# A change to a kernel

A Trainium2 kernel in Tile. Each change is traced through the code before it is run; then its result is given, and at the end why.

## The inputs

From the reference program:

~~~python
D_MODEL = 1024
BATCH = 1
SEQ = 1024
DEPTH = 1
PLE_DIM = 256
D_RG = D_MODEL // 2
RG_BLOCKS = 8
RG_BLOCK = D_RG // RG_BLOCKS
CONV_WIDTH = 4
RG_C = 8.0
D_HG = D_MODEL // 2
HG_HEAD_DIM = 128
HG_HEADS = D_HG // HG_HEAD_DIM
HG_CHUNK = 64
D_MIX = D_RG + D_HG
D_IN = 2 * D_RG + 4 * D_HG
EPS = 1e-6
DEPTH_2 = 2
CHUNK = 64
Q_BLOCK = 128
N_A = DEPTH_2 // 2
N_B = DEPTH_2 - N_A
ALPHA = (2.0 * DEPTH_2) ** 0.25
BETA = (8.0 * DEPTH_2) ** -0.25
A_HEAD_DIM = 64
A_HEADS = D_MODEL // A_HEAD_DIM
LORA_W = 64
LORA_A = 64
LORA_G = 128
GN_EPS = 64e-5
B_HEAD_DIM = 64
B_HEADS = D_MODEL // (2 * B_HEAD_DIM)
SUBLN_EPS = 1e-5
REL_BUCKETS = 32
REL_MAX_DIST = 128
D_FF = 4 * D_MODEL
LN_EPS = 1e-5
_drawn_inputs = setup_inputs
def setup_inputs(seed=0):
    out = dict(first_inputs(seed))
    for name, value in second_inputs(seed + 1).items():
        if name != "x":
            out[name + "_2"] = value
    return out
def setup_inputs(seed=0):
    import zlib
    import numpy as np
    out = dict(_drawn_inputs(seed))
    spreads = {}
    factors = {'rg_ba': 8.0,
     'rg_bx': 7.06,
     'hg_lb': 8.0,
     'ple_norm_w': 3.186,
     'b_ple_gate': 3.121,
     'a_w1_2': 8.0,
     'a_w2_2': 8.0,
     'a_a0_2': 7.095,
     'a_k_k_2': 6.255,
     'a_k_a_2': 5.414,
     'a_lnx_g_2': 5.913,
     'a_lnx_b_2': 8.0,
     'b_subln_g_2': 5.21}
    for name, (base, spread) in spreads.items():
        noise = np.random.default_rng([zlib.crc32(name.encode()), seed]).standard_normal(out[name].shape)
        drawn = base * np.exp(spread * noise) if base else spread * noise
        out[name] = __import__('jax').numpy.asarray(drawn.astype(out[name].dtype))
    for name, factor in factors.items():
        out[name] = (out[name] * factor).astype(out[name].dtype)
    return out
~~~

## The kernel

This version passes the check below. Parts that the changes do not touch are left out, as marked.

~~~python
import math
from contextlib import ExitStack
import concourse.bass as bass
from concourse import mybir
F32 = mybir.dt.float32
F32R = mybir.dt.float32r
I32 = mybir.dt.int32
AF = mybir.ActivationFunctionType
ALU = mybir.AluOpType
AX = mybir.AxisListType
PSUM = bass.MemoryType.PSUM
DRAM = bass.MemoryType.DRAM
P = 128
T = 1024
D = 1024
H2 = 512
NT = T // P
NK = D // P
EPS = 1e-6
# ... lines 20 to 33 left out
    def tile(self, shape, dtype, tag, **kw):
        return self.pools.get(tag, self.pools.get(None)).tile(shape, dtype, tag=tag, **kw)
class Net:
    def __init__(self, tc, t, ctx):
        self.tc, self.nc, self.t, self.ctx = tc, tc.nc, t, ctx
        self.cp = self.pool(ctx, "const", 1, side="right")
        self.axb = None
        self.wcols = 1024
    def pool(self, ctx, name, bufs, side="left", space=None):
        kw = {} if space is None else {"space": space}
        if space is not DRAM:
            kw["reuse_waits"] = "tile"
        if space is None:
            kw["side"] = side
        return ctx.enter_context(self.tc.tile_pool(name=name, bufs=bufs, **kw))
# ... lines 49 to 74 left out
        hi = wp.tile([P, nk, n], F32R, tag="wh", name="wh")
        lo = wp.tile([P, nk, n], F32R, tag="wl", name="wl")
# ... lines 77 to 81 left out
                raw = wp.tile([P, kk, width], F32, tag="wr", name="wr", bufs=self.wraw)
# ... lines 83 to 87 left out
    def mm3(self, ps, wl, xr, ks, first=True, last=True):
        nc = self.nc
        n = len(ks)
        for i, k in enumerate(ks):
            ah, al = wl(k)
            bh, bl = xr(k)
            nc.tensor.matmul(out=ps, lhsT=ah, rhs=bh, start=first and i == 0, stop=False)
            nc.tensor.matmul(out=ps, lhsT=ah, rhs=bl, start=False, stop=False)
            nc.tensor.matmul(out=ps, lhsT=al, rhs=bh, start=False, stop=last and i == n - 1)
    def transp(self, out, in_):
        p = in_.shape[0]
        b = in_.base_partition() if callable(in_.base_partition) else in_.base_partition
        self.nc.tensor.transpose(out, in_, self.ident[b : b + p, b : b + p])
    def tok_to_feat(self, pp, src, put):
        for g in range(2):
            ps = pp.tile([P, 512], F32, tag="ax", name="psT", bufs=self.axb)
# ... lines 104 to 120 stand in the diff
        with ExitStack() as ctx:
            sp = self.pool(ctx, "vs", 1)
            pp = self.pool(ctx, "vp", 2, space=PSUM)
            for i, rows in enumerate((rows1, rows2)):
                r = sp.tile([P, P], F32, name=f"vr{i}")
                nr = sum(n for _, n in rows)
                o = 0
                for name, n in rows:
                    a = t[name]
                    fl = a.rearrange(" ".join("abcd"[: len(a.shape)]) + " -> (" + " ".join("abcd"[: len(a.shape)]) + ")")
                    nc.gpsimd.dma_start(out=r[o : o + n, :], in_=fl.rearrange("(r p) -> r p", p=P))
# ... lines 132 to 138 stand in the diff
                    self.vec[name] = v[:, o : o + n]
                    o += n
    def stage1(self, yh, yl):
        nc, t = self.nc, self.t
        with ExitStack() as ctx:
            up = self.pool(ctx, "u", 1)
            uh = up.tile([P, NK, T], F32R, name="uh")
            ul = up.tile([P, NK, T], F32R, name="ul")
            wp = self.pool(ctx, "w1", 2)
            self.wraw = 2
            pp = Tagged({k: self.pool(ctx, "ps1" + k, 4, space=PSUM) for k in ("mm", "ax")})
            with ExitStack() as c2:
                xp = self.pool(c2, "x1", 2)
                nw = self.rowvec(xp, t["norm_mix_w"][0], "nmw")
                for h in range(2):
# ... lines 154 to 163 left out
                    self.ts(ms, ssq, 1.0 / D, ALU.mult, EPS, ALU.add)
# ... lines 165 to 180 left out
            subs = []
            for u in units:
                for q, c in enumerate(colsof(u)):
                    subs.append((u, q, c))
            loaded = {}
            def load(i):
                if i < len(subs):
                    loaded[i] = self.unit(wp, t["w_in"][0], 0, NK, [subs[i][2]], P)
# ... lines 189 to 192 left out
            for i, (u, part, c) in enumerate(subs):
                wh, wl = loaded.pop(i)
                pss = []
                for h in range(2):
                    ps = pp.tile([P, 512], F32, tag="mm", name="psmm")
# ... lines 198 to 204 left out
                load(i + 3)
                if u[0] == "r":
                    if part == 0:
                        st = self.rg_x(wk, pp, u[1], pss)
                    else:
                        self.rg_g(wk, u[1], pss, st, yh, yl)
                elif part == 0:
                    st = self.gla_f(wk, pss)
                elif part == 1:
                    self.gla_q(wk, u[1], pss, st)
                elif part == 2:
                    self.gla_v(wk, pp, pss, st)
                else:
                    self.gla(wk, sm, pp, u[1], pss, st, yh, yl)
# ... lines 219 to 225 stand in the diff
        self.ts(z, lam, -1.0, ALU.mult)
        self.tt(z, lam, z, ALU.max)
        self.act(e, z, AF.Exp, scale=-1.0)
        self.ts(z, e, 2.0, ALU.add)
        nc.vector.reciprocal(out=z, in_=z)
        self.tt(z, z, e, ALU.mult)
        self.tt(e, z, z, ALU.mult)
        terms = [2.0 / (2 * i + 1) for i in range(10)]
        nc.vector.memset(p, terms[-1])
        for c in terms[-2::-1]:
            self.tt(p, p, e, ALU.mult)
            self.ts(p, p, c, ALU.add)
        self.tt(p, p, z, ALU.mult)
        self.ts(z, lam, -1.0, ALU.mult, 0.0, ALU.max)
        self.tt(p, p, z, ALU.add)
        self.sp8 = cp.tile([P, 4], F32, name="sp8")
        self.nsp8 = cp.tile([P, 4], F32, name="nsp8")
        self.ts(self.sp8, p, 8.0, ALU.mult)
        self.ts(self.nsp8, p, -8.0, ALU.mult)
        hl = self.vec["hg_lb"]
# ... lines 246 to 251 left out
        self.lb = cp.tile([P, 4], F32, name="lb")
        self.oml = cp.tile([P, 4], F32, name="oml")
# ... lines 254 to 267 left out
    def rg_x(self, wk, pp, j, pss):
        nc = self.nc
        cw, cb = self.vec["conv_w"], self.vec["conv_b"]
        prev_x = None
        st = []
        for h in range(2):
# ... lines 274 to 289 left out
            self.act(r, pr, AF.Sigmoid, bias=self.vec["rg_ba"][:, j : j + 1])
            g = wk.tile([P, 512], F32, tag="ke", name="gi", bufs=4)
            self.act(g, pi, AF.Sigmoid, bias=self.vec["rg_bx"][:, j : j + 1])
# ... lines 293 to 335 left out
    def gla_q(self, wk, hd, pss, st):
# ... lines 337 to 346 left out
        for h in range(2):
            s, ke, qe = st["s"][h], st["ke"][h], st["qe"][h]
            b = wk.tile([P, 512], F32, tag="tmp", name="b", bufs=3)
            nc.vector.tensor_tensor_scan(out=b, data0=self.scan, data1=s, initial=0.0, op0=ALU.mult, op1=ALU.add)
# ... lines 351 to 365 left out
    def gla(self, wk, sm, pp, hd, pss, st, yh, yl):
# ... lines 367 to 374 left out
        for h in range(2):
# ... lines 376 to 418 left out
            sq = wk.tile([P, 512], F32, tag="tmp", name="sq", bufs=3)
            self.act(sq, po, AF.Square)
            ss = sm.tile([P, 4], F32, name="gss")
            nc.vector.tensor_reduce(out=ss, in_=sq.rearrange("p (m n) -> p m n", m=4), axis=AX.X, op=ALU.add)
            self.ts(ss, ss, 1.0 / P, ALU.mult, EPS, ALU.add)
            rs = self.rsqrt(sm, ss, 4)
            self.tt(
                sq.rearrange("p (m n) -> p m n", m=4), po.rearrange("p (m n) -> p m n", m=4),
# ... lines 427 to 429 left out
            for m in range(4):
                self.transp(py[:, cols(m)], sq[:, cols(m)])
            self.stt(gs, py, self.vec["hg_norm_w"], gs, ALU.mult, ALU.mult)
            self.split(yh[:, 4 + hd, half(h)], yl[:, 4 + hd, half(h)], gs)
    def stage2(self, yh, yl, xf, x1d):
        nc, t = self.nc, self.t
        with ExitStack() as ctx:
# ... lines 437 to 439 left out
            ep = self.pool(ctx, "pt2", 1)
            xhi = self.pool(ctx, "x2hi", 1)
            wk = self.pool(ctx, "wk2", 2)
            pp = Tagged({k: self.pool(ctx, "ps2" + k, 4, space=PSUM) for k in ("mm", "ax")})
# ... lines 444 to 448 left out
            pt = ep.tile([P, 2, T], F32, name="pt")
# ... lines 450 to 458 left out
            for q in range(4):
                c = slice(256 * q, 256 * q + 256)
                wh, wl = self.unit(wp, t["w_out"][0], 0, NK, [256 * q], 256)
                for m in range(NT):
                    ps = pp.tile([P, 512], F32, tag="mm", name="psm")[:, :256]
# ... lines 464 to 473 left out
            for q in range(4):
# ... lines 475 to 480 left out
                for m in range(NT):
                    bank = pp.tile([P, 512], F32, tag="mm", name="psg")
                    ps, pq = bank[:, :256], bank[:, 256:]
# ... lines 484 to 506 left out
    def rms(self, wk, x, w, out=None):
# ... lines 508 to 511 left out
        self.ts(ss, ss, 1.0 / D, ALU.mult, EPS, ALU.add)
        rs = self.rsqrt(wk, ss, 1)
        self.stt(out, x, rs, w, ALU.mult, ALU.mult)
        return out
    def alloc3(self, ctx):
        p = self.pool(ctx, "c3", 1, side="right")
        self.sgh = p.tile([P, T], F32R, name="sgh")
        self.sgl = p.tile([P, T], F32R, name="sgl")
        self.pc = p.tile([P, NK, 16], F32, name="pc")
        self.bonus = p.tile([P, NT, 16], F32, name="bonus")
    def sigmoid(self, out, in_, bias=None):
        if bias is None:
            self.act(out, in_, AF.Tanh, scale=0.5)
        else:
            self.act(out, in_, AF.Tanh, scale=0.5, bias=bias)
        self.act(out, out, AF.Copy, scale=0.5, bias=0.5)
# ... lines 528 to 538 stand in the diff
            pp = Tagged({k: self.pool(ctx, f"ps3{k}", 4, space=PSUM) for k in ("ax", None)})
            mu = self.vec["a_mu_2"]
            cst = {}
            mu1 = lp.tile([P, 6 * NK], F32, name="mu1")
            self.ts(mu1, mu, -1.0, ALU.mult, 1.0, ALU.add)
            def consts():
                cst["rk"] = rk = lp.tile([P, NK, 2], F32, name="selrk")
                for f in range(NK):
                    self.ts(rk[:, f], self.sel2, self.vec["a_r_k_2"][:, f : f + 1], ALU.mult)
                cst["hv"] = hv = lp.tile([P, 4, NK], F32, name="hv")
                self.ts(hv[:, 0], self.vec["a_w0_2"], 0.5, ALU.mult)
# ... lines 550 to 560 stand in the diff
                nc.scalar.copy(out=b48, in_=raw.rearrange("h (f p) -> h f p", p=P))
                cst["w2"] = []
                for b, nm in enumerate(("a_w2_2", "a_a2_2")):
                    raw = wp.tile([P, D], F32, tag="wr", name="lraw", bufs=2)
                    for r in range(2):
                        nc.sync.dma_start(out=raw[64 * r : 64 * r + 64], in_=t[nm][0])
                    w = lp.tile([P, D], F32R, name=f"w2{b}")
                    l = slice(64 - 64 * b, 128 - 64 * b)
                    nc.scalar.copy(out=w, in_=raw)
                    self.tt(w[l], raw[l], w[l].bitcast(F32), ALU.subtract)
                    cst["w2"].append(w)
            def mix1(i, k, h, tag, bufs=None):
                c = 8 * i + k
                x = wk.tile([P, H2], F32, tag="wk", name="mx")
                self.act(x, xf[h][:, k, 0:H2], AF.Copy, scale=mu[:, c : c + 1])
                self.stt(x, xf[h][:, k, 1 : H2 + 1], mu1[:, c : c + 1], x, ALU.mult, ALU.add)
                mh = mp.tile([P, H2], F32R, tag=tag + "h", name=tag + "h", bufs=bufs)
                ml = mp.tile([P, H2], F32R, tag=tag + "l", name=tag + "l", bufs=bufs)
# ... lines 579 to 581 left out
                raw = wp.tile([P, NK, n], F32, tag="wr", name="lraw", bufs=2)
# ... lines 583 to 591 left out
            def lora1(ps, w, i, h, k, first, last):
                mx = mix1(i, k, h, "lm", 2)
                self.mm3(ps, lambda _: (w[0][:, k], w[1][:, k]), lambda _: mx, range(1), first, last)
            def steps_mix(i, h, dst):
                return [lambda k=k: dst.append(mix1(i, k, h, "m")) for k in range(NK)]
            def unit_v(nh, q):
                return self.unit(wp, t["a_w_v_2"][0], 2 * q * P, 2, [512 * nh], 512)
            def steps_v(h, xv, first=None):
                t0 = h * H2
                st = {"w": first}
                def step(nh, q):
                    if q == 0:
                        st["ps"] = [pp.tile([P, 512], F32, tag="ax", name="psv") for _ in range(4)]
                    ps = st["ps"]
                    wh, wl = st.pop("w", None) or unit_v(nh, q)
                    for m in range(4):
                        self.mm3(
                            ps[m],
                            lambda k: (xv[2 * q + k][0][:, cols(m)], xv[2 * q + k][1][:, cols(m)]),
                            lambda k: (wh[:, k], wl[:, k]), range(2), q == 0, q == 3,
                        )
                        if q == 3:
                            v = wk.tile([P, 512], F32, tag="wk", name="v")
                            v3 = v.rearrange("p (b j n) -> p b j n", b=2, n=64)
                            nc.scalar.copy(out=v3, in_=ps[m].rearrange("p (j b n) -> p b j n", b=2, n=64))
                            nc.sync.dma_start(
                                out=vd[t0 + m * P : t0 + m * P + P, :, 256 * nh : 256 * nh + 256],
                                in_=v.rearrange("p (b x) -> p b x", b=2),
                            )
                return [lambda nh=nh, q=q: step(nh, q) for nh in range(2) for q in range(4)]
            def dense(nm, f, x):
                wh, wl = self.unit(wp, t[nm][0], 0, NK, [f * P], P)
                p = pp.tile([P, 512], F32, tag="mm", name="psrk", bufs=3)
                self.mm3(p, lambda k: (wh[:, k], wl[:, k]), lambda k: x[k], range(NK))
                return p
            def steps_k(xk, ks, n16):
                st = {}
                def step(f):
                    if f == 0:
                        st["pn"] = pp.tile([P, 512], F32, tag="lo", name="pn", bufs=1)[:48]
                    pn = st["pn"]
                    p = dense("a_w_k_2", f, xk)
                    kr = kp.tile([P, 512], F32, tag="kr", name="kr")
# ... lines 635 to 641 stand in the diff
                        self.ts(s, pn, 1e-24, ALU.max)
                        self.newton(y, a, s)
                        yr = lp.tile([48, 512], F32R, tag="n16", name="n16")
                        nc.scalar.copy(out=yr, in_=y)
                        self.tt(yr[32:48], y[32:48], yr[32:48].bitcast(F32), ALU.subtract)
                        n16.append(yr)
                return [lambda f=f: step(f) for f in range(NK)]
            def steps_wa(h, out):
                st = {}
                def step(i, k):
                    if k == 0:
                        st["ps"] = pp.tile([P, 512], F32, tag="lo", name="psl", bufs=1)
                        st["w"] = lora_w(("a_w1_2", "a_a1_2")[i], 64)
                    ps = st["ps"]
                    lora1(ps, st["w"], (1, 4)[i], h, k, k == 0, k == NK - 1)
                    if k == NK - 1:
                        x = wk.tile([P, H2], F32, tag="wk", name="sx")
                        self.act(x, ps, (AF.Tanh, AF.Copy)[i])
                        xh = lp.tile([P, H2], F32R, tag=f"th{i}", name="th")
                        if i == 0:
                            out.append(lp.tile([P, H2], F32R, tag="tl", name="tl"))
                        out.append(xh)
                        r = slice(64 * i, 64 * i + 64)
                        nc.scalar.copy(out=xh, in_=x)
                        self.tt(out[0][r], x[r], xh[r].bitcast(F32), ALU.subtract)
                return [lambda i=i, k=k: step(i, k) for i in range(2) for k in range(NK)]
            def steps_g(h):
                st = {}
                def step(k):
                    if k == 0:
                        st["ps"] = pp.tile([P, 512], F32, tag="lo", name="psl", bufs=1)
                        st["w"] = lora_w("a_g1_2", 128)
                    lora1(st["ps"], st["w"], 5, h, k, k == 0, k == NK - 1)
                    if k == NK - 1:
                        g = wk.tile([P, H2], F32, tag="wk", name="g")
                        self.sigmoid(g, st["ps"])
                        self.split(self.sgh[:, half(h)], self.sgl[:, half(h)], g)
                return [lambda k=k: step(k) for k in range(NK)]
            def steps_r(h, xr, ks, n16, la):
                tail = []
                def step(f):
                    if f < NK:
                        ps = self.time_mix_pe(pp, f, n16[0], la, cst)
                        pr = dense("a_w_r_2", f, xr)
                    if len(tail) > 1 or f >= NK:
                        self.time_mix_bonus(pp, *tail.pop(0))
                    if f < NK:
                        tail.append(self.time_mix(wk, f, h, pr, ks[f], ps, cst, abd))
                return [lambda f=f: step(f) for f in range(NK + 2)]
            def weave(main, *sides):
                for i, s in enumerate(main):
                    for sd in sides:
                        for z in sd[len(sd) * i // len(main) : len(sd) * (i + 1) // len(main)]:
                            z()
                    s()
            xv = []
# ... lines 698 to 715 stand in the diff
    def newton(self, y, a, x):
        self.ts(y.bitcast(I32), x.bitcast(I32), -0.5, ALU.mult, MAGIC, ALU.add)
        for _ in range(3):
            self.tt(a, x, y, ALU.mult)
            self.stt(a, a, -0.5, y, ALU.mult, ALU.mult)
            self.stt(y, a, 1.5, y, ALU.add, ALU.mult)
    def time_mix_pe(self, pp, f, n16, la, cst):
        nc = self.nc
        tl = la[0]
        ps = []
        for b in range(2):
            r = slice(64 * b, 64 * b + 64)
            w = cst["w2"][b]
            p = pp.tile([P, 512], F32, tag="ax", name="psl2")
            nc.tensor.matmul(out=p, lhsT=w[:, cols(f)], rhs=la[1 + b], start=True, stop=False)
            nc.tensor.matmul(out=p, lhsT=w[r, cols(f)], rhs=tl[r], start=False, stop=True)
            ps.append(p)
        pn = pp.tile([P, 512], F32, tag="ax", name="pnb")
        nc.tensor.matmul(out=pn, lhsT=cst["b48"][:, f], rhs=n16, start=True, stop=True)
        return ps[0], ps[1], pn
    def time_mix(self, wk, f, h, pr, kr, ps, cst, abd):
        nc = self.nc
        pw, pa, pn = ps
        hv = cst["hv"]
        def tmp(name):
            return wk.tile([P, 512], F32, tag="wk", name=name)
# ... lines 742 to 749 left out
        self.stt(kk, kr, self.vec["a_k_k_2"][:, fc], pn, ALU.mult, ALU.mult)
# ... lines 751 to 753 left out
        nc.vector.tensor_tensor_scan(out=cs, data0=self.scan, data1=sg, initial=0.0, op0=ALU.mult, op1=ALU.add)
        pt = wk.tile([P, 8, 65], F32, tag="pt", name="pt", bufs=2)
# ... lines 756 to 769 left out
        self.tt(v3(pd), rr, kt, ALU.mult)
        for n, x in enumerate((art, bkt)):
            nc.sync.dma_start(out=abd[n, f * P : f * P + P, 8 * h : 8 * h + 8], in_=x)
        return f, h, pd, cst
    def time_mix_bonus(self, pp, f, h, pd, cst):
        nc = self.nc
        pb = pp.tile([P, 512], F32, tag="ax", name="pb")
        for m in range(4):
            nc.tensor.matmul(out=pb[:, 2 * m : 2 * m + 2], lhsT=pd[:, cols(m)], rhs=cst["rk"][:, f], start=True, stop=True)
        nc.scalar.copy(
            out=self.bonus[:, 4 * h : 4 * h + 4, 2 * f : 2 * f + 2], in_=pb[:, 0:8].rearrange("p (m n) -> p m n", n=2)
        )
    def stage3b(self, abd, vd, yod, wkv):
        nc, t = self.nc, self.t
# ... lines 784 to 791 stand in the diff
            lp = self.pool(ctx, "lnx", 1)
            pp = self.pool(ctx, "ps4", 2, space=PSUM)
            px = self.pool(ctx, "ps4x", 3, space=PSUM)
            def bank(name):
                return px.tile([P, 512], F32, tag="x", name=name)
            loads = {0: self.wkv_load(gp, 0, abd), 1: self.wkv_load(gp, 1, abd)}
            vs = {0: self.wkv_values(qp, 0, vd)}
            wkv.fetch(mp, 0)
            for z in wkv.merge(mp, bank, 0):
                z()
            preps = {0: {}}
            for z in self.wkv_prepare(bank, gp, 0, loads.pop(0), preps[0]):
                z()
            lg = self.rowvec(lp, t["a_lnx_g_2"][0], "lnxg")
            lb = self.rowvec(lp, t["a_lnx_b_2"][0], "lnxb")
            raw = ep.tile([P, D], F32, tag="e0", name="g2raw")
            nc.sync.dma_start(out=raw, in_=t["a_g2_2"][0])
            g2h = gn.tile([P, D], F32R, name="g2h")
            g2l = gn.tile([P, D], F32R, name="g2l")
            self.split(g2h, g2l, raw)
            S = qp.tile([P, 8, 64], F32, tag="S", name="S")
            nc.vector.memset(S, 0.0)
            zs = [[gn.tile([P, 8, 64], F32, name=f"z{i}{b}") for b in range(2)] for i in range(2)]
            for z in zs:
# ... lines 816 to 824 stand in the diff
                if c + 2 < NC:
                    loads[c + 2] = self.wkv_load(gp, c + 2, abd)
                prep = [None] * 4
                if c + 1 < NC:
                    vs[c + 1] = self.wkv_values(qp, c + 1, vd)
                    preps[c + 1] = {}
                    prep = self.wkv_prepare(bank, gp, c + 1, loads.pop(c + 1), preps[c + 1])
                mg = wkv.merge(mp, bank, c + 1) if c + 1 < NC else [None] * 2
                fill = [[prep[0], mg[0]], [prep[1]], [prep[2], prep[3], mg[1]]]
                if i == 1 and q + 2 < NC // GQ:
                    ahead = wkv.solve(q + 2, bank)
                if i in (1, 2) and q + 2 < NC // GQ:
                    fill[0] += [ahead["scores"][2 * i - 2]]
                    fill[1] += [ahead["scores"][2 * i - 1]]
                    if i == 2:
                        fill[1] += ahead["start"]
# ... lines 841 to 852 stand in the diff
                    y = ep.tile([P, D], F32, tag="e1", name="ey")
                S = self.wkv_chunk(qp, pp, c, c % 2, preps.pop(c), wkv.x[q][0][:, i], S, y, vs.pop(c), zs[c % 2], fill)
                if c % 2 == 1:
                    out = self.wkv_out(ep, qp, bank, c // 2, y, lg, lb, g2h, g2l, vd, yod)
                    late += [[out[0]], [out[1]]]
            for l in late:
                for z in l:
                    z()
    def wkv_load(self, gp, c, abd):
        nc = self.nc
        ars = tuple(gp.tile([P, 8, P], F32, tag=f"ar{b}", name="ar", bufs=3) for b in range(2))
        lo, hi = slice(0, 64), slice(64, 128)
        bk = gp.tile([P, 8, P], F32, tag="bk", name="bk")
        nc.gpsimd.memset(ars[0][hi], 0.0)
# ... lines 867 to 887 left out
    def wkv_prepare(self, bank, gp, c, load, out):
# ... lines 889 to 893 left out
        def gram(b, q):
# ... lines 895 to 899 left out
            ps = bank("pm1")
# ... lines 901 to 907 left out
        def turn(g):
# ... lines 909 to 912 left out
            pt = bank("pbt")
# ... lines 914 to 923 left out
    def wkv_chunk(self, qp, pp, c, i, prep, xt, S, y, vs, zs, fill):
# ... lines 925 to 928 left out
        def fills(k):
            for z in fill[k]:
# ... lines 931 to 976 left out
    def wkv_out(self, ep, qp, bank, m, y, lg, lb, g2h, g2l, vd, yod):
# ... lines 978 to 983 left out
        def stats():
            v = st["v"] = ep.tile([P, D], F32, tag="e0", name="ev")
# ... lines 986 to 1001 left out
            sq = ep.tile([P, D], F32, tag="e2", name="esq", bufs=1)
            self.act(sq, y, AF.Square)
            va = qp.tile([P, 16], F32, tag="va", name="va")
            nc.vector.tensor_reduce(out=va, in_=h3(sq), axis=AX.X, op=ALU.add)
            self.ts(va, va, 1.0 / 64, ALU.mult, GN_EPS, ALU.add)
            st["rs"] = self.rsqrt(qp, va, 16)
        def apply():
# ... lines 1009 to 1012 left out
            for g in range(2):
                ps = bank("pgate")
# ... lines 1015 to 1040 left out
    def tail(self, fx, wp, srcd, w, resd, ln1, w1, w2, ln2, outd, feats):
        nc = self.nc
        xh, xl = fx
        FC = 512
        NC = 4 * D // FC
        self.wraw = 2
        with ExitStack() as ctx:
            xlo = self.pool(ctx, "xlo", 1, side="right")
            hid = self.pool(ctx, "hidh", 5, side="right")
            xhi = self.pool(ctx, "xhi", 1, side="right")
# ... lines 1051 to 1067 left out
            def outer(m, q, us, nk, act, first):
# ... lines 1069 to 1071 left out
                if first:
# ... lines 1073 to 1116 left out
            for c in range(NC):
                if c + 1 < NC:
# ... lines 1119 to 1125 left out
            us = [self.unit(wp, w2, (NC - 1) * FC, 4, [256 * q], 256) for q in range(4)]
            for m in range(NT):
                for q in range(4):
                    down(NC - 1, m, q, us[q])
# ... lines 1130 to 1136 left out
    def attn_setup(self, ap, stripd):
# ... lines 1138 to 1146 left out
        with ExitStack() as ctx:
            sp = self.pool(ctx, "as", 1)
            pp = self.pool(ctx, "aps", 2, space=PSUM)
            lm = sp.tile([P, 256], F32, name="lm")
            nc.sync.dma_start(out=lm, in_=t["b_lam_2"][0].rearrange("a b -> (a b)").partition_broadcast(P))
            l3 = lm.rearrange("p (a b c) -> p a b c", a=2, b=2)
            pr = sp.tile([P, 2, 64], F32, name="lpr")
            self.tt(pr, l3[:, :, 0], l3[:, :, 1], ALU.mult)
            e = sp.tile([P, 2], F32, name="le")
# ... lines 1156 to 1159 left out
            oh = sp.tile([32, 384], F32, name="oh")
            nc.sync.dma_start(out=oh, in_=t["c_bucket"])
            rb = sp.tile([32, 8], F32, name="rb")
            nc.sync.dma_start(out=rb, in_=t["rel_bias_2"])
            far = sp.tile([32, 8], F32, name="far")
            nc.sync.dma_start(out=far, in_=t["rel_bias_2"][15].partition_broadcast(32))
            self.tt(rb, rb, far, ALU.subtract)
            for j in range(8):
                w = sp.tile([32, P], F32, tag="rbw", name="rbw", bufs=2)
# ... lines 1169 to 1171 left out
                s = sp.tile([P, 384], F32, tag="strip", name="strip", bufs=2)
# ... lines 1173 to 1175 left out
                bias = sp.tile([P, 256], F32, tag="bias", name="bias", bufs=2)
# ... lines 1177 to 1181 left out
        lo, hi = slice(0, 64), slice(64, 128)
# ... lines 1183 to 1194 left out
    def attention(self, c2, fx, wp, stripd, kqd, od):
        nc, t = self.nc, self.t
        xh, xl = fx
        with ExitStack() as ctx:
            vp = self.pool(ctx, "V", 1, side="right")
# ... lines 1200 to 1203 left out
            for src, d, sc in ((t["b_w_kv_2"], 0, 1.0), (t["b_w_q_2"][0], 2, 0.125)):
                for u in range(8):
                    wh, wl = self.unit(wp, src, 0, NK, [P * u], P)
                    for h in range(2):
                        ps = pp.tile([P, 512], F32, tag="mm", name="pskq")
# ... lines 1209 to 1218 left out
            kp = self.pool(ctx, "kst", 1, side="right")
            K = [(kp.tile([P, 16, 256], F32R, name="k0"), 0)]
            qps = [self.pool(ctx, "qst0", 1, side="right")]
            first = self.attn_block(qps[0], K, kqd, 0)
            for q in range(4):
                us = [self.unit(wp, t["b_w_kv_2"], H2 * n, 4, [D + 256 * q], 256) for n in range(2)]
                for m in range(NT):
                    ps = pp.tile([P, 512], F32, tag="mm", name="psv")[:, :256]
# ... lines 1227 to 1231 left out
            c2.close()
# ... lines 1233 to 1236 left out
            self.attn_blocks(ctx, V, K, qps, kqd, first, od)
    def attn_blocks(self, ctx, V, K, qps, kqd, first, od):
        nc = self.nc
        wk = self.pool(ctx, "wkq", 2)
        pp = self.pool(ctx, "psq", 2, space=PSUM)
        qs, Os, ss = {0: first}, {}, {}
        def scores(ps, qb, j, s):
# ... lines 1244 to 1262 left out
        def weights(qb, j):
# ... lines 1264 to 1267 left out
            if nk <= 512:
                ps = pp.tile([P, 2, 512], F32, tag="s", name="pss")
                pss = [ps[:, s, :nk] for s in range(2)]
                for s in range(2):
                    scores(ps[:, s], qb, j, s)
                nc.vector.tensor_reduce(out=mx, in_=ps[:, :, :nk], axis=AX.X, op=ALU.max, negate=True)
            else:
                pss = []
                for s in range(2):
                    ps = pp.tile([P, T], F32, tag="s", name="pss")[:, :nk]
                    scores(ps, qb, j, s)
# ... lines 1279 to 1290 left out
            pt = wk.tile([P, NT, P], F32, tag="pt", name="pt")
# ... lines 1292 to 1298 left out
        def values(qb, j, pt, r):
# ... lines 1300 to 1307 left out
            sq = wk.tile([P, P], F32, tag="osq", name="osq")
            self.act(sq, o, AF.Square, accum_out=ss[qb][:, j : j + 1])
# ... lines 1310 to 1316 left out
        items = [(qb, j) for qb in range(NT) for j in range(8)]
        ws, ps = {}, {}
        for n in range(len(items) + 3):
            if n < len(items):
                qb, j = items[n]
                if j == 0 and qb + 1 < NT:
                    qs[qb + 1] = self.attn_block(qps[(qb + 1) % 2], K, kqd, qb + 1)
                ws[n] = weights(qb, j)
            if 0 <= n - 1 < len(items):
                ps[n - 1] = combine(*items[n - 1], *ws.pop(n - 1))
            if 0 <= n - 2 < len(items):
                values(*items[n - 2], *ps.pop(n - 2))
            if n >= 3 and items[n - 3][1] == 7:
                norm(items[n - 3][0])
# ... lines 1331 to 1337 stand in the diff
        x1d = dram("x1d", [T, D])
        abd = dram("abd", [2, D, T // 64, 2, 64])
        vd = dram("vd", [T, 2, H2])
        yod, x3d, od = (dram(n, [T, D]) for n in ("yod", "x3d", "od"))
        kqd = [dram(n, [D, T]) for n in ("khd", "kld", "qhd", "qld")]
        sad, sxd, snd = (dram(n, [4, 2, 2, 4, 8, 32, 32]) for n in ("sad", "sxd", "snd"))
        stripd = dram("stripd", [8, P * 384])
        with ExitStack() as c3:
            with ExitStack() as c2:
                with ExitStack() as c1:
                    yp = self.pool(c1, "y", 1)
# ... lines 1349 to 1354 stand in the diff
                        self.pool(c, f"xf{h}", 1, side="right").tile([P, NK, H2 + 1], F32, name=f"xf{h}")
                        for h, c in ((1, c2), (0, cx))
                    ][::-1]
                    nc.vector.memset(xf[0][:, :, 0:1], 0.0)
                    self.stage2(yh, yl, xf, x1d)
                wkv = self.stage3a(
                    cx, xf, abd, vd, lambda: Wkv(self, self.pool(c2, "solve", 1, side="right"), abd, sad, sxd, snd)
                )
                self.stage3b(abd, vd, yod, wkv)
        lng, lnb = t["ln_g_2"], t["ln_b_2"]
        c4 = ExitStack()
        fx, wp = self.tail_pools(c4)
        self.tail(
            fx, wp, yod, t["a_w_o_2"][0], x1d, (lng[0, 0], lnb[0, 0]),
# ... lines 1369 to 1371 left out
        with ExitStack() as cx:
# ... lines 1373 to 1377 left out
class Wkv:
    GQ = 4
    def __init__(self, net, sp, abd, sad, sxd, snd):
        self.net, self.nc, self.sp, self.abd = net, net.nc, sp, abd
        self.sad, self.sxd, self.snd = sad, sxd, snd
        self.keys = (slice(0, 64), slice(64, 128))
        self.lo = (slice(0, 32), slice(64, 96))
        self.hi = (slice(32, 64), slice(96, 128))
        self.off, self.x = {}, {}
        self.op = None
    def solve(self, q, bank):
        net, nc, sp, GQ = self.net, self.nc, self.sp, self.GQ
        keys, lo, hi = self.keys, self.lo, self.hi
        nb = 32 * GQ
        st = {}
        flat = "b k c j s t -> (b k c j) s t"
        src = self.abd.rearrange("n (j p) c a x -> n a p j c x", p=P)
# ... lines 1395 to 1406 stand in the diff
            ps = bank("pab")
            for b in range(2):
                for j in range(8):
                    nc.tensor.matmul(
                        out=ps[keys[b], 64 * j : 64 * j + 64], lhsT=qb[keys[b], j], rhs=qa[keys[b], j], start=True, stop=True
                    )
            p3 = ps.rearrange("p (j n) -> p j n", j=8)
            for b in range(2):
                for r, t in ((lo[b], slice(0, 32)), (hi[b], slice(32, 64))):
                    m = net.wkvm[r, t].unsqueeze(1).to_broadcast([32, 8, 32])
                    net.tt(st["gb"][r, i], p3[r, :, t], m, ALU.mult)
                nc.scalar.copy(out=self.off[q][lo[b], i], in_=p3[lo[b], :, 32:64])
            if i == GQ - 1:
                for b in range(2):
                    for k, r in ((0, lo[b]), (1, hi[b])):
                        nc.sync.dma_start(out=self.sad[q, b, k].rearrange("c j s t -> s c j t"), in_=st["gb"][r])
        def start():
            A = sp.tile([P, 32, 32], F32, tag="sa", name="sa")[:nb]
            nc.sync.dma_start(out=A, in_=self.sad[q].rearrange(flat))
            X = sp.tile([P, 32, 32], F32, tag="sx", name="sx")[:nb]
            W = sp.tile([P, 32, 32], F32, tag="sw", name="sw")[:nb]
# ... lines 1428 to 1438 left out
        def finish():
# ... lines 1440 to 1444 left out
        return {
            "scores": [lambda i=i: scores(i) for i in range(GQ)],
            "start": [start],
            "subs": [lambda u=u: sub(u) for u in range(31)],
            "finish": [finish],
        }
    def fetch(self, mp, q):
        nc, lo, hi, GQ = self.nc, self.lo, self.hi, self.GQ
        xt = mp.tile([P, GQ, 8, 64], F32, tag="xt", name="xt")
        xn = mp.tile([P, GQ, 8, 32], F32, tag="xn", name="xn")
        for b in range(2):
            nc.sync.dma_start(out=xn[lo[b]], in_=self.snd[q, b, 0].rearrange("c j s t -> s c j t"))
            nc.sync.dma_start(out=xt[hi[b], :, :, 32:64], in_=self.sxd[q, b, 1].rearrange("c j s t -> s c j t"))
            nc.sync.dma_start(out=xt[lo[b], :, :, 0:32], in_=self.sxd[q, b, 0].rearrange("c j s t -> s c j t"))
            nc.gpsimd.memset(xt[hi[b], :, :, 0:32], 0.0)
        self.x[q] = xt, xn
    def merge(self, mp, bank, c):
        nc, lo, hi = self.nc, self.lo, self.hi
        q, i = divmod(c, self.GQ)
        st = {}
        def first():
            xt, xn = self.x[q]
            off = self.off[q]
            p1 = bank("pt1")
            tm = st["tm"] = mp.tile([P, 8, 32], F32, tag="tm", name="tm")
            for b in range(2):
                for j in range(8):
                    nc.tensor.matmul(
                        out=p1[hi[b], 32 * j : 32 * j + 32], lhsT=off[lo[b], i, j], rhs=xn[lo[b], i, j], start=True, stop=True
                    )
                nc.scalar.copy(out=tm[hi[b]], in_=p1[hi[b], 0:256].rearrange("p (j n) -> p j n", j=8))
        def second():
            xt, xn = self.x[q]
            tm = st["tm"]
            p2 = bank("pt2")
            for b in range(2):
                for j in range(8):
                    nc.tensor.matmul(
                        out=p2[lo[b], 32 * j : 32 * j + 32], lhsT=tm[hi[b], j], rhs=xt[hi[b], i, j, 32:64],
                        start=True, stop=True,
                    )
                nc.scalar.copy(out=xt[lo[b], i, :, 32:64], in_=p2[lo[b], 0:256].rearrange("p (j n) -> p j n", j=8))
# ... lines 1487 to 1493 stand in the diff
    c[:, 128:256] = same & (i[:, None] <= i[None, :])
# ... lines 1495 to 1505 stand in the diff
    large = 8 + (np.log(nf / np.float32(8)) / np.float32(math.log(16.0)) * np.float32(8)).astype(np.int32)
    bucket = np.where(rel > 0, 16, 0) + np.where(n < 8, n, np.minimum(large, 15))
    oh = (np.arange(32)[:, None] == bucket[None, :]).astype(np.float32)
    b48 = (np.arange(48)[:, None] % 32 == (np.arange(D) // 64)[None, :]).astype(np.float32)
    return {"c_cst": c, "c_bucket": oh, "c_b48": b48}
_INS = [
    "x", "p", "norm_mix_w", "w_in", "conv_w", "conv_b", "rg_wa", "rg_ba", "rg_wx", "rg_bx", "rg_lambda", "hg_lb",
    "hg_norm_w", "w_out", "ple_norm_w", "w_ple_gate", "b_ple_gate", "w_ple_proj", "final_norm_w", "a_mu_2",
    "a_w_r_2", "a_w_k_2", "a_w_v_2", "a_w_o_2", "a_w0_2", "a_w1_2", "a_w2_2", "a_a0_2", "a_a1_2", "a_a2_2", "a_g1_2",
    "a_g2_2", "a_k_k_2", "a_k_a_2", "a_r_k_2", "a_lnx_g_2", "a_lnx_b_2", "b_w_kv_2", "b_w_q_2", "b_lam_2",
    "b_subln_g_2", "b_w_o_2", "rel_bias_2", "mlp_w1_2", "mlp_w2_2", "ln_g_2", "ln_b_2",
]
def kernel(**inputs):
    import numpy as np
# ... lines 1520 to 1524 left out
    data = {n: np.ascontiguousarray(inputs[n]) for n in _INS}
# ... lines 1526 to 1530 left out
    with tile.TileContext(nc, schedule_with_timeline_sim=True) as tc, ExitStack() as ctx:
# ... lines 1532 to 1534 left out
~~~

## The check

Each version is built for the chip and then run in the instruction-level simulator with its race detector on. The run must end, and the outputs must be finite and agree with the reference within bounds. A version can fail by a data race, a semaphore race, a deadlock, NaN or inf, wrong values, a read of memory that it has not written, or a refusal by the build. The simulator fills memory that was never written with NaN and refuses most reads of bytes that still belong to an earlier tile. Tile gives a tile its slot at its first write; tiles of one tag take their slots in the order in which the code first writes them, while other ready work may be reordered; a deadlock over slots is found when the kernel is built. The race detector takes semaphore waits and drains, with what follows from them, as order. Queue order serves between TensorE's matmuls and transposes, except in the row-tile case below; on another engine it does not order a compute instruction's write after an earlier compute instruction's read, whatever the distance. It also counts as data races, when nothing orders them, two engines on one PSUM bank and 32-partition quadrant, reads included; two matmuls from different row tiles of one tiling mode into one bank and quadrant; and two Pool instructions in which different Q7 cores both read or both write the same 16 partitions, the cores being counted from each operand's start partition. A wait on an engine's compute instruction covers its earlier compute instructions. Most reads of SBUF or PSUM bytes last written under another tensor's name are refused, padding included.

## Change 1, to the kernel above

~~~diff
--- before.py
+++ after.py
@@ -104,17 +104,17 @@
             for i in range(4):
                 self.transp(ps[:, cols(i)], src[:, cols(4 * g + i)])
             put(g, ps.rearrange("p (a b) -> p a b", a=4))
-    def setup(self):
+    def setup(self, early):
         nc, t, cp = self.nc, self.t, self.cp
+        self.ep = self.pool(early, "early", 1, side="right")
         c = cp.tile([P, t["c_cst"].shape[1]], F32, name="cst")
         nc.scalar.dma_start(out=c, in_=t["c_cst"])
         self.ident = c[:, 0:128]
         self.glam = c[:, 128:256]
         self.wkvm = c[:, 256:384]
-        self.bones = c[:, 384:512]
-        self.sel2 = c[:, 512:514]
-        self.epsc = c[:, 514:515]
-        self.scan = c[:, 516:1028]
+        self.heads = c[:, 384:446]
+        self.sel2 = c[:, 398:400]
+        self.scan = c[:, 446:958]
         rows1 = [("conv_w", 16), ("conv_b", 4), ("rg_ba", 4), ("rg_bx", 4), ("rg_lambda", 4), ("hg_lb", 8), ("hg_norm_w", 1)]
         rows2 = [("a_mu_2", 48), ("a_w0_2", 8), ("a_a0_2", 8), ("a_k_k_2", 8), ("a_k_a_2", 8), ("a_r_k_2", 8)]
         self.vec = {}
@@ -132,7 +132,7 @@
                     o += n
                 ps = pp.tile([P, P], F32, name="vps")
                 self.transp(ps[:, :nr], r[:nr, :])
-                v = cp.tile([P, nr], F32, name=f"vec{i}")
+                v = (cp if i else self.ep).tile([P, nr], F32, name=f"vec{i}")
                 nc.scalar.copy(out=v, in_=ps[:, :nr])
                 o = 0
                 for name, n in rows:
@@ -219,7 +219,7 @@
     def rg_setup(self, sm, gp):
         nc, t = self.nc, self.t
         lam = self.vec["rg_lambda"]
-        cp = self.cp
+        cp = self.ep
         z = sm.tile([P, 4], F32, name="rga")
         e = sm.tile([P, 4], F32, name="rgb")
         p = sm.tile([P, 4], F32, name="rgc")
@@ -528,11 +528,11 @@
     def stage3a(self, cx, xf, abd, vd, wkv):
         nc, t = self.nc, self.t
         with ExitStack() as ctx:
-            lp = self.pool(ctx, "lora", 1)
             self.wraw = 2
             wp = self.pool(ctx, "w3", 3)
-            wke = self.pool(ctx, "wk3", 8)
             mpe = self.pool(ctx, "mix", 11)
+            lp = self.pool(ctx, "lora", 1)
+            wke = self.pool(ctx, "wk3", 7)
             kp = self.pool(ctx, "ks", NK)
             mp = Tagged({"mh": mpe, "ml": mpe, None: self.pool(ctx, "lmix", 2)})
             wk = Tagged({"wk": wke, None: self.pool(ctx, "wk3b", 2)})
@@ -550,11 +550,6 @@
                 self.ts(hv[:, 1], self.vec["a_a0_2"], 0.5, ALU.mult)
                 self.ts(hv[:, 2], self.vec["a_k_a_2"], 0.5, ALU.mult)
                 self.ts(hv[:, 3], self.vec["a_k_a_2"], -0.5, ALU.mult, 1.0, ALU.add)
-                cst["h48"] = h48 = lp.tile([P, NK, 48], F32, name="h48")
-                nc.gpsimd.memset(h48, 0.0)
-                for f in range(NK):
-                    for o in (0, 32):
-                        nc.vector.tensor_copy(h48[:, f, o + 2 * f : o + 2 * f + 2], self.sel2)
                 cst["b48"] = b48 = lp.tile([48, NK, P], F32R, name="b48")
                 raw = wp.tile([P, D], F32, tag="wr", name="lraw", bufs=2)[:48]
                 nc.sync.dma_start(out=raw, in_=t["c_b48"])
@@ -635,7 +630,8 @@
                     nc.scalar.copy(out=kr, in_=p)
                     sq = wk.tile([P, 512], F32, tag="wk", name="sq")
                     self.act(sq, p, AF.Square, scale=self.vec["a_k_k_2"][:, f : f + 1])
-                    nc.tensor.matmul(out=pn, lhsT=cst["h48"][:, f], rhs=sq, start=f == 0, stop=f == NK - 1)
+                    w = self.heads[:, 14 - 2 * f : 62 - 2 * f]
+                    nc.tensor.matmul(out=pn, lhsT=w, rhs=sq, start=f == 0, stop=f == NK - 1)
                     ks.append(kr)
                     if f == NK - 1:
                         s, y, a = (wk.tile([P, 512], F32, tag="wk", name=n)[:48] for n in ("s16", "y16", "a16"))
@@ -698,18 +694,18 @@
             first = unit_v(0, 0)
             weave(steps_mix(3, 0, xv))
             consts()
-            solve = {"scores": [], "start": [], "subs": []}
+            def solves(q):
+                s = w.solve(q, lambda name: pp.tile([P, 512], F32, tag="mm", name=name, bufs=3))
+                return s["scores"] + s["start"] + s["subs"] + s["finish"]
             for h in range(2):
                 xk, xr, xv2, ks, n16, la = [], [], [], [], [], []
-                weave(steps_v(h, xv, first), steps_mix(2, h, xk), steps_wa(h, la), solve["scores"] + solve["start"])
-                weave(steps_k(xk, ks, n16), steps_mix(0, h, xr), steps_g(h), solve["subs"])
+                weave(steps_v(h, xv, first), steps_mix(2, h, xk), steps_wa(h, la), solves(0) if h else [])
+                weave(steps_k(xk, ks, n16), steps_mix(0, h, xr), steps_g(h), solves(1) if h else [])
                 if h == 0:
                     cx.close()
                     w = wkv()
-                    solve = w.solve(0, lambda name: pp.tile([P, 512], F32, tag="mm", name=name, bufs=3))
                     weave(steps_r(h, xr, ks, n16, la), steps_mix(3, 1, xv2))
                 else:
-                    solve["finish"][0]()
                     weave(steps_r(h, xr, ks, n16, la))
                 xv, first = xv2, None
         return w
@@ -784,8 +780,8 @@
         NC, GQ = T // 64, wkv.GQ
         with ExitStack() as ctx:
             gp = self.pool(ctx, "grp", 2)
+            mp = self.pool(ctx, "merge", 2)
             qp = self.pool(ctx, "seq", 2)
-            mp = self.pool(ctx, "merge", 2)
             wkv.op = self.pool(ctx, "off", 2)
             gn = self.pool(ctx, "gn", 1)
             ep = self.pool(ctx, "epi", 2)
@@ -816,9 +812,6 @@
                 nc.gpsimd.memset(z[0][64:128], 0.0)
                 nc.gpsimd.memset(z[1][0:64], 0.0)
             late = []
-            solve = wkv.solve(1, bank)
-            for z in solve["scores"] + solve["start"]:
-                z()
             ahead = None
             for c in range(NC):
                 i, q = c % GQ, c // GQ
@@ -841,12 +834,12 @@
                 if i == 3:
                     solve = ahead
                 n = q + 2 if i == 3 else q + 1
-                if i != 2 and n < NC // GQ:
-                    a, b = ((0, 16), (16, 31)) [i] if q == 0 and i < 2 else {3: (0, 11), 0: (11, 21), 1: (21, 31)}[i]
+                if i != 2 and 1 < n < NC // GQ:
+                    a, b = {3: (0, 11), 0: (11, 21), 1: (21, 31)}[i]
                     for k in range(3):
                         fill[k] += solve["subs"][a + (b - a) * k // 3 : a + (b - a) * (k + 1) // 3]
-                    if i == 1:
-                        fill[2] += solve["finish"] + [lambda q=q: wkv.fetch(mp, q + 1)]
+                if i == 1 and n < NC // GQ:
+                    fill[2] += (solve["finish"] if q else []) + [lambda q=q: wkv.fetch(mp, q + 1)]
                 if late:
                     fill[2] += late.pop(0)
                 if c % 2 == 0:
@@ -1331,7 +1324,8 @@
     def run(self, out):
         tc, t, nc = self.tc, self.t, self.nc
         ctx = self.ctx
-        self.setup()
+        early = ExitStack()
+        self.setup(early)
         dp = self.pool(ctx, "dram", 1, space=DRAM)
         def dram(name, shape):
             return dp.tile(shape, F32, name=name)
@@ -1349,6 +1343,7 @@
                     yh = yp.tile([P, NK, T], F32R, name="yh")
                     yl = yp.tile([P, NK, T], F32R, name="yl")
                     self.stage1(yh, yl)
+                    early.close()
                     self.alloc3(c3)
                     cx = ExitStack()
                     xf = [
@@ -1395,12 +1390,14 @@
         def scores(i):
             c = q * GQ + i
             if i == 0:
-                if q:
+                if q > 1:
                     st["gb"] = self.op.tile([P, GQ, 8, 32], F32, tag="gb", name="gb", bufs=1)
                 else:
                     st["gb"] = sp.tile([P, GQ, 8, 32], F32, tag="sx", name="gb")
-                self.off[q] = (sp if q in (0, 3) else self.op).tile([P, GQ, 8, 32], F32, tag="off", name="off")
-            pool = self.op if q and i % 2 else sp
+                self.off[q] = (self.op if q == 2 else sp).tile(
+                    [P, GQ, 8, 32], F32, tag="off", name="off", bufs=1 if q == 2 else 2
+                )
+            pool = self.op if q > 1 and i % 2 else sp
             qa, qb = (pool.tile([P, 8, 64], F32, tag=n, name=n, bufs=1) for n in ("qa", "qb"))
             nc.sync.dma_start(out=qa, in_=src[0, 0][:, :, c])
             nc.sync.dma_start(out=qb, in_=src[1, 0][:, :, c])
@@ -1487,7 +1484,7 @@
         return [first, second]
 def consts():
     import numpy as np
-    c = np.zeros((P, 1028), np.float32)
+    c = np.zeros((P, 958), np.float32)
     i = np.arange(P)
     c[:, 0:128] = np.eye(P)
     same = (i[:, None] // 64) == (i[None, :] // 64)
@@ -1495,11 +1492,10 @@
     s, tq = (i % 64)[:, None], np.arange(64)[None, :]
     c[:, 256:320] = s < tq
     c[:, 320:384] = s <= tq
-    c[:, 384:512] = same
-    c[:, 512] = i < 64
-    c[:, 513] = i >= 64
-    c[:, 514] = EPS
-    c[:, 516:1028] = (np.arange(512) % 64 != 0)[None, :]
+    for o in (398, 430):
+        c[:, o] = i < 64
+        c[:, o + 1] = i >= 64
+    c[:, 446:958] = (np.arange(512) % 64 != 0)[None, :]
     rel = np.arange(384) - 255
     n = np.abs(rel)
     nf = np.maximum(n, 1).astype(np.float32)
~~~

### Trace

**Step 1. The hunks in order.**
- `setup(early)`: opens the right-side pool "early"; `bones`, `epsc` removed; `heads` = c 384:446, `sel2` = 398:400, `scan` = 446:958.
- `vec0` goes to `self.ep`; `vec1` stays in const.
- `rg_setup`: `cp = self.ep`, so `sp8`, `nsp8`, `lb`, `oml` move.
- `stage3a`: pool order changes; "wk3" goes from 8 to 7 buffers.
- `h48` is removed, and its matmul reads `self.heads[:, 14 - 2 * f : 62 - 2 * f]`.
- `solves(q)`: groups 0 and 1 are both woven into h=1, on PSUM tag "mm".
- `stage3b`: "merge" opens before "seq"; the group 1 solve is removed; the `subs`, `finish` and `fetch` conditions change.
- `run`: `early` is opened, then closed after `stage1`.
- `Wkv.scores`: pool choice and `bufs` for `gb`, `off`, `qa`, `qb`.
- `consts()`: 958 columns, with the head columns at 398 and 430.

**Step 2. Do the constant columns match their readers?** In `heads`, ones columns stand at indices 14, 15 (c 398, 399) and 46, 47 (c 430, 431). For f=0 the slice is 14:62, putting ones at 0, 1 and 32, 33. For f=3 it is 8:56: 6, 7 and 38, 39. For f=7 it is 0:48: 14, 15 and 46, 47. These are exactly the removed `o + 2 * f` places with o in (0, 32). Every other column is zero from `np.zeros((P, 958))`. The slice ends at 62, which is the width. The operand is F32 in SBUF, 48 columns, 4-byte aligned, partitions from 0. `sel2` at 398:400 holds the pair, and 446 + 512 = 958. Any reader of `bones` or `epsc` would be in left-out lines; none is printed.

**Step 3. Do the moved vectors live long enough?** `rows1` holds the conv, rg and hg vectors, read in `rg_x`, `gla` and `rg_setup`, all under `stage1`. `early.close()` follows `self.stage1(yh, yl)`. The later printed reads (`a_mu_2`, `a_w0_2`, `a_a0_2`, `a_k_k_2`, `a_k_a_2`, `a_r_k_2`) are in `rows2`, so in const. On the right side "const" lies below "early", and `alloc3` opens "c3" only after the close, so the stack order holds.

**Step 4. Is group 1's data in `abd` when `solves(1)` reads it?** `time_mix` writes chunks `8 * h : 8 * h + 8`. With h=0 that is chunks 0 to 7. Group 1 reads c = 4..7 during h=1. `w = wkv()` is bound at the end of h=0, and `solves` is called only `if h`. The `w` inside the `steps_k` step is local to that function. No name error and no missing data.

**Step 5. Does "wk3" with 7 buffers still suffice?** The users of tag "wk" in the second weave are `mx` in `mix1`, `g` in `steps_g`, and `sq`, `s`, `y`, `a` in `steps_k`. At h=0 the weave is `weave(steps_k(xk, ks, n16), steps_mix(0, h, xr), steps_g(h), [])`. Main and the two real sides have 8 steps each, so trip i emits mix step i, g step i, then k step i, because the sides come before `s()`.

First writes on tag "wk" are then, per trip: mx of the mix (M_i), mx of the gate (G_i), sq_i. Trip 7 adds `g` between G_7 and sq_7.

The PSUM tag "lo" has `bufs=1`. On trip 0, `psl` of `steps_g` is first written by `lora1`, before `pn` of `steps_k`. So `psl` has the slot until `self.sigmoid(g, st["ps"])` has read it, after gate step 7. `pn` has its first write in the f=0 matmul and must wait for that.

Consequently every sq_i, read by `nc.tensor.matmul(out=pn, lhsT=w, rhs=sq, ...)`, keeps its "wk" slot until gate step 7 is complete.

**Step 6. Are other tiles also held, so that the count would have failed at 8?** "mix" has 11 buffers per tag and `xk` keeps 8 until dense 7, since each dense reads all eight. So xr0..xr2 fit, and M_3 is held for an `mh` slot. "mm" has 3 buffers, so dense 7 needs the buffer of p4, hence sq_4 written. Up to sq_4 the holders are sq_0..sq_4, M_3 and M_4, that is 7 slots. The peak with G_4 is sq_0..sq_3, M_3, M_4, G_4: also 7. Then dense 5, 6 and 7 can run, `xk` is released, and M_3 and M_4 finish. This stretch fits both 8 and 7.

**Step 7. The last trip by hand.** After trip 6 the holders are sq_0..sq_6, seven tiles.
- With 8 buffers, one slot remains. M_7, G_7 and `g` pass through it in turn; `psl` is released by the sigmoid, `pn` starts, and the sq tiles drain. Eight is exactly enough, which agrees with the passing version.
- With 7 buffers, M_7 has no slot. G_7 comes after M_7 in tag order, so gate step 7 cannot run. `psl` therefore never closes, `pn` never gets the single "lo" slot, and none of sq_0..sq_6 is released.

The cycle is: M_7's slot needs a `pn` matmul; that needs `psl` released; that needs G_7; that needs M_7's slot first. Could reordering avoid it? sq_0..sq_6 are first written before M_7 on the same tag, and `psl` before `pn` on "lo"; both orders are fixed by the code. The `bufs` override does not help: `mx` and `sq` pass none, and `Tagged` sends "wk" to `wke`, made with 7. The cycle stands at h=0, before any new solve is emitted.

**Step 8. Remaining places: the solve buffers.** For q = 0 and 1, `gb` takes tag "sx" in `sp`, and `off` takes `sp` with `bufs=2`. Group 2 uses `self.op` with `bufs=1`; group 3 reuses group 0's `off` slot, whose last read is the merge of chunk 3. Group 3's scores are emitted at q=1, i = 1 and 2, after that merge. The body of `sub` is left out.

**Step 9. Remaining places: the `stage3b` schedule.** At q=0, i=0 and 1, n=1 fails `1 < n`, so the undefined `solve` is not touched. At i=1, `fetch(mp, 1)` is added without `finish`, since group 1 finished in `stage3a`. At i=3, n=2 and `solve = ahead` takes the `ahead` that was set at i=1. For q=1: i=0 gives subs 11:21, i=1 gives 21:31, then `finish` and the fetch of 2. At q=2, i=3, n=4 is out of range. The ranges cover 31 subs. The merge of chunk 4 is emitted at c=3, after the fetch at c=1.

**Step 10. Weighing.** The constants, the early pool, the `abd` order and the group schedule close. The single fault found is the slot cycle of step 7: seven `sq` tiles fill all of "wk3" while `pn` waits behind `psl` for the one "lo" bank. It follows from fixed orders and holds on every schedule. The forecast is that the build reports a deadlock over slots, before any simulation.

Verdict before the run: it deadlocks (chance of passing: 6 in 100).

### Result

The version deadlocked.

~~~text
DeadlockException: Deadlock detected!
Tile pt_6752 (needed by I-6753, InstMemset from kernel.py::752) is waiting for a slot of tag 'pt' (without tag= or offset=, a tile's tag is its name) of pool 'wk3b' (bufs=2); all of that tag's slots are held by pt_6602, pt_6674.
Tile pn_6118 (needed by I-6154, InstMatmult from kernel.py::634) is waiting for a slot of tag 'lo' of pool 'ps3None' (bufs=1); all of that tag's slots are held by psl_6101.
Tile wh_6782 (needed by I-6786, InstTensorCopy from kernel.py::61) is waiting for a slot of tag 'wh' (without tag= or offset=, a tile's tag is its name) of pool 'w3' (bufs=3); all of that tag's slots are held by wh_6560, wh_6632, wh_6704.
Tile wr_6933 (needed by I-6934, InstDMACopy from kernel.py::84) is waiting for a slot of tag 'wr' (without tag= or offset=, a tile's tag is its name) of pool 'w3' (bufs=2); all of that tag's slots are held by wr_6784, wr_6862.
Tile mx_6473 (needed by I-6474, InstActivation from kernel.py::50) is waiting for a slot of tag 'wk' of pool 'wk3' (bufs=7); all of that tag's slots are held by sq_6152, sq_6205, sq_6258, sq_6311, sq_6364, sq_6417, sq_6470.
Tile psrk_6710 (needed by I-6711, InstMatmult from kernel.py::94) is waiting for a slot of tag 'mm' of pool 'ps3None' (bufs=3); all of that tag's slots are held by psrk_6501, psrk_6566, psrk_6638.
If the tiles on a line above must be live at the same time, raise bufs= for their tag or give some of them another tag.
  line 1527, in kernel: with tile.TileContext(nc, schedule_with_timeline_sim=True) as tc, ExitStack() as ctx:
~~~

## Trying a fix

Step 7 found this: mx_6473 is M_7's tile, the seven sq tiles from sq_6152 to sq_6470 fill "wk3", and pn_6118 waits for psl_6101's "lo" slot. The repair finishes the gate before `steps_k` begins, without another buffer.

~~~diff
--- before.py
+++ after.py
@@ -700,6 +700,7 @@
             for h in range(2):
                 xk, xr, xv2, ks, n16, la = [], [], [], [], [], []
-                weave(steps_v(h, xv, first), steps_mix(2, h, xk), steps_wa(h, la), solves(0) if h else [])
-                weave(steps_k(xk, ks, n16), steps_mix(0, h, xr), steps_g(h), solves(1) if h else [])
+                lora = steps_wa(h, la) + steps_g(h)
+                weave(steps_v(h, xv, first), steps_mix(2, h, xk), lora, solves(0) if h else [])
+                weave(steps_k(xk, ks, n16), steps_mix(0, h, xr), solves(1) if h else [])
                 if h == 0:
                     cx.close()
~~~

All steps of the three `psl` tiles, the gate's sigmoid included, now precede `pn` on "lo", so each sq drains. In the second weave at most M_3 to M_7 wait for "mix", leaving two of seven slots. Space is unchanged. The main risk is `time_mix`, whose left-out temporaries may need more than seven slots beside waiting mixes; the left-out tags of `lora_w` are a smaller one. Success is more likely than not. Chance of passing: 77 in 100.

The patched version passed the check.

The run confirms that the patched version builds and agrees with the reference in simulation; it was not run on a chip. The patch cures the fault for the check by emitting the gate's steps beside `steps_v` instead of `steps_k`, and gives up that second interleaving. Seven buffers also proved enough for `time_mix`, whose temporaries are partly left out. Mixes can still wait for "mix" slots wherever `steps_mix` is woven beside steps that read eight earlier mixes, so its count of 11 remains a place to watch.

## Why change 1 failed

The rule is the check's: tiles of one tag are first written in code order. A weave that emits a `psl` before `pn` on the single "lo" slot, but `psl`'s last matmuls after seven of `pn`'s inputs, needs another "wk" slot for what must still pass. Before the change the eighth buffer of "wk3" supplied it. The other waits in the message, on `pt`, `wh`, `wr` and `psrk`, are likely consequences.

On a chip. The build stops while the instructions are being ordered, so no program exists and nothing reaches a chip.

The trace in hindsight. Step 7 decided it, using the orders fixed in step 5.

Step 6 recounts correctly: 11 − 8 leaves `xr` three places, and the peak before the last trip is 7.

Step 2 left readers of `bones` and `epsc` open, and step 8 the body of `sub`, both in left-out lines. The patched version keeps those parts of the change, so the check found no fault there.

To carry over. When a change lowers a pool's buffer count, find a consumer that waits for a slot of another tag, and the last tile of the lowered pool that the work holding that slot still needs. Count the tiles of the lowered pool's tag that are first written before that last tile and are held for the consumer, and add the slots that the tiles still to pass need at one time, which is one where they pass in turn. Otherwise emit the work that holds the other slot before the consumer's inputs fill the pool.
